# A change to a kernel

A Trainium2 kernel in Tile for eight cores. Each change is traced through the code before it is run; then its result is given, and at the end why.

## The inputs

From the reference program:

~~~python
D_MODEL = 2048
BATCH = 1
SEQ = 512
DEPTH = 1
D_MIX = D_MODEL
D_LRU = D_MIX // 2
D_RWKV = D_MIX - D_LRU
LRU_HEADS = 4
LRU_HEAD_DIM = D_LRU // LRU_HEADS
CONV_WIDTH = 4
LRU_C = 8.0
RWKV_HEAD_DIM = 64
RWKV_HEADS = D_RWKV // RWKV_HEAD_DIM
W_LORA = 64
A_LORA = 64
G_LORA = 160
RWKV_PROJ_W = 3 * D_RWKV + W_LORA + A_LORA + G_LORA
IN_W = 2 * D_LRU + RWKV_PROJ_W
D_FF = -(-8 * D_MODEL // (3 * 256)) * 256
N_MOD = 6
RMS_EPS = 1e-6
GN_EPS = 64e-5
L2_EPS = 1e-12
kernel_name = "hybrid_rglru_rwkv7_adaln_layer"
_IN_SPLITS = [D_LRU, 2 * D_LRU]
_RWKV_SPLITS = [int(s) for s in np.cumsum([D_RWKV, D_RWKV, D_RWKV, W_LORA, A_LORA])]
_first_inputs = setup_float32
~~~

The reference program's inputs, by name, type and shape, before any split over the cores:

~~~text
x: bfloat16 [1, 512, 2048]
c: bfloat16 [1, 2048]
w_ada: bfloat16 [1, 2048, 12288]
b_ada: bfloat16 [1, 12288]
norm_mix_g: bfloat16 [1, 2048]
w_in: bfloat16 [1, 2048, 5408]
conv_w: bfloat16 [1, 4, 1024]
conv_b: bfloat16 [1, 1024]
lru_wa: bfloat16 [1, 4, 256, 256]
lru_ba: bfloat16 [1, 1024]
lru_wx: bfloat16 [1, 4, 256, 256]
lru_bx: bfloat16 [1, 1024]
lru_lambda: bfloat16 [1, 1024]
rwkv_mu: bfloat16 [1, 3360]
rwkv_w0: bfloat16 [1, 1024]
rwkv_w2: bfloat16 [1, 64, 1024]
rwkv_a0: bfloat16 [1, 1024]
rwkv_a2: bfloat16 [1, 64, 1024]
rwkv_g2: bfloat16 [1, 160, 1024]
rwkv_k_k: bfloat16 [1, 1024]
rwkv_k_a: bfloat16 [1, 1024]
rwkv_r_k: bfloat16 [1, 16, 64]
rwkv_ln_g: bfloat16 [1, 1024]
rwkv_ln_b: bfloat16 [1, 1024]
w_out: bfloat16 [1, 2048, 2048]
norm_ffn_g: bfloat16 [1, 2048]
w_gu: bfloat16 [1, 2048, 11264]
w_down: bfloat16 [1, 5632, 2048]
final_norm_g: bfloat16 [2048]
~~~

## The kernel

This version passes the check below. Parts that the changes do not touch are left out, as marked.

~~~python
import concourse.bass as bass
from concourse import mybir
BF = mybir.dt.bfloat16
F32 = mybir.dt.float32
ACT = mybir.ActivationFunctionType
OP = mybir.AluOpType
AX = mybir.AxisListType
R8 = ("core_a", "core_b", "hbm")
GRP = [list(range(8))]
P = 128
T = 512
EXPM = -0.6065306597126334
K = 1024
def input_shard_spec():
    row = (None, R8)
    return {
        "norm_mix_g": row, "norm_ffn_g": row, "final_norm_g": (R8,),
        "conv_b": row, "lru_ba": row, "lru_bx": row, "lru_lambda": row,
        "rwkv_w0": row, "rwkv_a0": row, "rwkv_k_k": row, "rwkv_k_a": row,
        "rwkv_ln_g": row, "rwkv_ln_b": row,
        "conv_w": (None, None, R8), "rwkv_r_k": (None, R8, None),
        "rwkv_w2": (None, None, R8), "rwkv_a2": (None, None, R8), "rwkv_g2": (None, None, R8),
# ... lines 23 to 25 left out
    }
def bc(ap, shape):
    return ap.broadcast_to(shape)
def kernel(tc, ins, outs):
    nc = tc.nc
    v, s, g, pe, sy = nc.vector, nc.scalar, nc.gpsimd, nc.tensor, nc.sync
    ds = bass.ds
    with (
        tc.sbuf_pool(name="big", bufs=1) as big,
        tc.sbuf_pool(name="cst", bufs=1) as cst,
        tc.psum_pool(name="ps", bufs=1) as psp,
    ):
        EN = mybir.EngineType
        ms = tc.manual_schedule(engines={EN.Activation, EN.SP, EN.Pool})
        ms.__enter__()
        cnt = [0]
        def B(i, shape=None, dt=F32):
            cnt[0] += 1
            return psp.tile(shape or [P, 512], dt, name=f"b{i}_{cnt[0]}", offset=i * 2 * K)
        def L(shape, dt, name, off):
            return big.tile(shape, dt, name=name, offset=int(off * K))
# ... lines 47 to 54 left out
        wk = L([P, 16, P], BF, "wk", 73.5)
        wr = L([P, 16, P], BF, "wr", 77.5)
        wv = L([P, 16, P], BF, "wv", 81.5)
        wlru = L([P, 16, P], BF, "wlru", 85.5)
        wgt = L([P, 16, P], BF, "wgt", 89.5)
        ya = L([P, 8, T], BF, "ya", 94)
        yb = L([P, 8, T], BF, "yb", 102)
# ... lines 62 to 64 left out
        idf = cst.tile([P, P], F32, name="idf")
        idb = cst.tile([P, P], BF, name="idb")
        nidb = cst.tile([P, P], BF, name="nidb")
        bdb = cst.tile([P, P], BF, name="bdb")
        cent = cst.tile([P, P], BF, name="cent")
        bd64 = cst.tile([P, P], BF, name="bd64")
        onb = cst.tile([P, P], BF, name="onb")
        onf = cst.tile([P, P], F32, name="onf")
        mk2 = cst.tile([P, 2, P], BF, name="mk2")
        mkn = cst.tile([P, P], BF, name="mkn")
        v.memset(onf[:], 1.0)
        v.memset(onb[:], 1.0)
        g.affine_select(out=idf[:], in_=onf[:], pattern=[[1, P]], compare_op=OP.is_equal, fill=0.0, base=0, channel_multiplier=-1)
        for i, cmp in enumerate((OP.is_gt, OP.is_ge)):
            g.affine_select(out=mk2[:, i], in_=onb[:], pattern=[[1, P]], compare_op=cmp, fill=0.0, base=0, channel_multiplier=-1)
        g.affine_select(out=mkn[:], in_=onb[:], pattern=[[-1, P]], compare_op=OP.is_gt, fill=0.0, base=0, channel_multiplier=1)
        pid = nc.partition_id()
        DEP = mybir.DependencyInfo(mybir.DependencyClass.Sync, mybir.DependencyReason.DATA)
        iname = lambda i: getattr(i, "ins", i).name
        raw = lambda i: getattr(i, "ins", i)
        lds = []
        def ld(dst, src, after=(), depth=3):
            i = sy.dma_start(out=dst, in_=src)
            for a_ in after:
                tc.add_manual_dep(raw(i), iname(a_), DEP, reason="order")
            if len(lds) >= depth:
                tc.add_manual_dep(raw(i), iname(lds[-depth]), DEP, reason="throttle")
            lds.append(i)
            return i
        def ldt(dst, src, **kw):
            return sy.dma_start(out=dst, in_=src)
        tokt = cst.tile([1, 16], F32, name="tokt")
        ntok = [0]
        def token():
            i = g.memset(tokt[:, ntok[0]:ntok[0] + 1], 0.0)
            ntok[0] += 1
            return i
        cT = cst.tile([P, 16], BF, name="cT")
        sy.dma_start(out=cT[:], in_=ins["c"][0].rearrange("(p k) -> p k", k=16))
        nrow = cst.tile([4, P], BF, name="nrow")
# ... lines 105 to 110 left out
        brow = cst.tile([6, 256], BF, name="brow")
        sy.dma_start(out=brow[:], in_=ins["b_ada"][0].rearrange("(m c) -> m c", m=6)[:, ds(pid * 256, 256)])
        xin = ins["x"][0].rearrange("(a p) f -> p a f", p=P)
        row2 = cst.tile([14, P], BF, name="row2")
# ... lines 115 to 121 left out
        win = ins["w_in"][0].rearrange("(k p) c -> p k c", p=P)
        def wload(w_, o_, after=(), n=2):
            e_ = 16 // n
            for q in range(n):
                ld(w_[:, q * e_:(q + 1) * e_], win[:, q * e_:(q + 1) * e_, ds(pid * P + o_, P)], after)
        w2p = cst.tile([P, P], BF, name="w2p")
        a2p = cst.tile([P, P], BF, name="a2p")
        g2a = cst.tile([P, P], BF, name="g2a")
        g2b = cst.tile([P, P], BF, name="g2b")
        row3 = cst.tile([7, P], BF, name="row3")
        wa_ = cst.tile([P, 2, P], BF, name="wa_")
        wx_ = cst.tile([P, 2, P], BF, name="wx_")
        xown = cst.tile([P, 4, 256], BF, name="xown")
        fgb = cst.tile([P, 256], BF, name="fgb")
        gfb = cst.tile([P, 256], BF, name="gfb_b")
# ... lines 137 to 146 left out
        mAK = cst.tile([P, 2, 64], BF, name="mAK")
        mAB = cst.tile([P, 2, 64], BF, name="mAB")
        mPN = cst.tile([P, 64], BF, name="mPN")
        id2 = cst.tile([P, 64], BF, name="id2")
# ... lines 151 to 157 left out
        gne = cst.tile([P, 1], F32, name="gne")
        rme = cst.tile([P, 1], F32, name="rme")
        v.memset(gne[:], 64e-5)
        v.memset(rme[:], 1e-6)
        nhf = cst.tile([P, 1], F32, name="nhf")
        v.memset(nhf[:], -0.5)
        gsa = cst.tile([P, 8, 2, 2], F32, name="gsa")
        shfa = cst.tile([P, 8, 2], BF, name="shfa")
        lo_s = cst.tile([P, 3, 64], BF, name="lo_s")
# ... lines 167 to 169 left out
        def bcast(cx, dst, src, pat, sm):
            inc = cx.remote_dma_broadcast_einops(dst, src, remote_sem=sm, repeat=pat)
            cx.wait_inc(sm, inc, acquire=[dst])
        cs = cst.tile([P, 16], BF, name="cs")
        s.activation(cs[:], cT[:], ACT.Silu)
        s.preload_act_table_set("sigmoid_and_others")
        ssq = cst.tile([64, 2], F32, name="ssq")
        rsx = cst.tile([64, 1], F32, name="rsx")
# ... lines 178 to 193 left out
        col1 = cst.tile([P, 16], F32, name="col1")
# ... lines 195 to 203 left out
        mod4 = cst.tile([P, 2, 2], F32, name="mod4")
        v.tensor_tensor(mod4[:], pa[:, 0:4].rearrange("p (m t) -> p m t", m=2), bada[:, 0:2], OP.add)
        gs = cst.tile([P, 2, 2], F32, name="gs")
# ... lines 207 to 219 left out
        for k in range(16):
            G_ = gsa[:, k // 2, 0, k % 2:k % 2 + 1]
            S_ = gsa[:, k // 2, 1, k % 2:k % 2 + 1]
# ... lines 223 to 225 left out
            else:
                s.activation(o_, xnA[:, :, k], ACT.Identity, bias=S_, scale=G_)
        wa2 = L([P, 16, 4, 256], BF, "wa2", 0)
        rec_cm = tc.sbuf_pool(name="rec", bufs=1)
        rec = rec_cm.__enter__()
        def h1(n):
            return rec.tile([P, T], BF, tag="h1", bufs=10, name=n)
        def R_(shape, dt, n):
            return rec.tile(shape, dt, name=n)
        def l2(n):
            return rec.tile([P, T], F32, tag="l2", bufs=5, name=n)
        prf = cst.tile([P, 24], F32, name="prf")
        pr2 = B(6)
        pe.matmul(pr2[:, 0:14], lhsT=row2[:], rhs=idb[0:14, 0:14], start=True, stop=True)
        v.tensor_copy(prf[:, 0:14], pr2[:, 0:14])
        omu = cst.tile([P, 6], F32, name="omu")
        v.tensor_scalar(omu[:], prf[:, 0:6], -1.0, 1.0, OP.mult, OP.add)
        ka1 = cst.tile([P, 1], F32, name="ka1")
        v.tensor_scalar(ka1[:], prf[:, 7:8], -1.0, 1.0, OP.mult, OP.add)
        def pc(i):
            return prf[:, i:i + 1]
        MU, KK, KA, W0, A0, CW, CB, BA, BX, LAM, LNG, LNB, RKP = 0, 6, 7, 8, 9, 10, 14, 15, 16, 17, 18, 19, 20
        def proj(w_, p_, ks):
            for k in ks:
                pe.matmul(p_[:], lhsT=w_[:, k], rhs=hT[:, k, 2:514], start=k == 0, stop=k == 15)
        def mix(src, i, out, tmp):
            s.activation(tmp[:], src[:], ACT.Identity, scale=omu[:, i:i + 1])
            v.tensor_copy(out[:, 0:1], tmp[:, 0:1])
            v.scalar_tensor_tensor(out[:, 1:T], src[:, 0:T - 1], pc(MU + i), tmp[:, 1:T], OP.mult, OP.add)
        mixA = L([P, T], F32, "mixA", 35)
        mixB = L([P, T], F32, "mixB", 37)
        rn = L([P, T], F32, "rn", 39)
        sw = L([P, T], F32, "sw", 41)
# ... lines 259 to 261 left out
        v.memset(cm[:].rearrange("p (c t) -> p c t", t=64)[:, :, 0:1], 0.0)
        E3p = R_([P, 8, 66], BF, "E3p")
        v.memset(E3p[:, :, 0:1], 1.0)
        v.tensor_copy(hown[:], hT[:, :, ds(pid * 64 + 1, 65)])
        plo = B(0)
# ... lines 267 to 271 left out
        lm2 = L([P, 3, 64], F32, "lm2", 38)
        v.tensor_tensor(lm[:], plo3[:, :, 1:65], bc(omu[:, 3:6].unsqueeze(2), [P, 3, 64]), OP.mult)
        v.tensor_tensor(lm2[:], plo3[:, :, 0:64], bc(prf[:, 3:6].unsqueeze(2), [P, 3, 64]), OP.mult)
        v.tensor_tensor(lm[:], lm[:], lm2[:], OP.add)
        s.activation(lo_s[0:64, 0], lm[0:64, 0], ACT.Tanh)
        s.activation(lo_s[:, 1:3], lm[:, 1:3], ACT.Sigmoid)
        v.tensor_copy(lo_s[64:128, 0], lm[64:128, 0])
        bcast(cc, lo_all[:], lo_s[:], "R p a t -> S p a R t", sem[1])
        t1k = token()
        pk = B(1)
        proj(wk, pk, range(16))
        for q in range(2):
            ld(wv[:, 8 * q:8 * q + 8], win[:, 8 * q:8 * q + 8, ds(pid * P + 4096, P)], (t1k,) if q else ())
        ldt(g2a[:], ins["rwkv_g2"][0][0:128], depth=4)
        ldt(g2b[96:128], ins["rwkv_g2"][0][128:160], depth=5)
        wload(wlru, 0)
        for i, n in enumerate(("conv_b", "lru_ba", "lru_bx", "lru_lambda")):
            ldt(row3[i:i + 1], ins[n][0:1], depth=4 + i)
        ldt(row3[4:5], ins["rwkv_ln_g"][0:1], depth=4)
        ldt(row3[5:6], ins["rwkv_ln_b"][0:1], depth=4)
        ldt(row3[6:7], ins["rwkv_r_k"][0].rearrange("h k -> (h k)").unsqueeze(0), depth=4)
        wload(wr, 2048)
        wload(wgt, 1024)
        ldt(wa_[:], ins["lru_wa"][0, 0].rearrange("(k p) c -> p k c", p=P), depth=4)
        ldt(wx_[:], ins["lru_wx"][0, 0].rearrange("(k p) c -> p k c", p=P), depth=4)
        km = h1("km")
        mix(pk, 1, km, mixA)
        kkr = L([P, T], BF, "kkr", 46)
        v.tensor_scalar(kkr[:], km[:], pc(KK), None, OP.mult)
        sq = L([P, T], BF, "sq", 47)
        v.tensor_tensor(sq[:], kkr[:], kkr[:], OP.mult)
        lo_f = [lo_all[:, i].rearrange("p r t -> p (r t)") for i in range(3)]
        pw, pav = B(2), B(3)
        pe.matmul(pw[:], lhsT=w2p[:], rhs=lo_f[0], start=True, stop=True)
        pe.matmul(pav[:], lhsT=a2p[:], rhs=lo_f[0], start=True, stop=True)
        s.activation(sw[:], pw[:], ACT.Sigmoid, bias=pc(W0))
        av = h1("av")
        s.activation(av[:], pav[:], ACT.Sigmoid, bias=pc(A0))
        s.preload_act_table_set("natural_log_exp_and_others")
        v.tensor_tensor_scan(Gp[:], cm[:], sw[:], 0.0, OP.mult, OP.add)
        psq = B(5)
        pe.matmul(psq[:], lhsT=bdb[:], rhs=sq[:], start=True, stop=True)
        v.tensor_scalar(rn[:], psq[:], 1e-24, None, OP.max)
        s.activation(rn[:], rn[:], ACT.Ln)
        s.activation(rn[:], rn[:], ACT.Exp, scale=-0.5)
        E2 = h1("E2")
        s.activation(E3p[:, :, 1:65], Gp[:].rearrange("p (c t) -> p c t", t=64), ACT.Exp, scale=EXPM)
        s.activation(E2[:], Gp[:], ACT.Exp, scale=-EXPM)
        eG = R_([P, 8], F32, "eG")
        s.activation(eG[:], Gp[:].rearrange("p (c t) -> p c t", t=64)[:, :, 63], ACT.Exp, scale=EXPM)
        c8 = lambda t_: t_[:].rearrange("p (c t) -> p c t", t=64)
        al = h1("al")
        v.tensor_tensor(al[:], kkr[:], rn[:], OP.mult)
        ar = R_([P, 2, 8, 64], BF, "ar")
        bh = h1("bh")
        v.tensor_tensor(bh[:], al[:], av[:], OP.mult)
        v.tensor_tensor(ar[:, 0], c8(al), E3p[:, :, 0:64], OP.mult)
        v.tensor_tensor(bh[:], bh[:], E2[:], OP.mult)
        kp = h1("kp")
        kh = h1("kh")
        g.tensor_scalar(kp[:], av[:], pc(KA), ka1[:], OP.mult, OP.add)
        g.tensor_tensor(kp[:], kp[:], km[:], OP.mult)
        v.tensor_tensor(kh[:], kp[:], E2[:], OP.mult)
        def low(n):
            return tc.high_priority(offset=-n)
        vm = R_([P, T], BF, "vm")
        pv = B(4)
        proj(wv, pv, range(16))
        mix(pv, 2, vm, mixA)
        pg = B(6)
        gT = R_([P, T], BF, "gT")
        with low(100):
            pe.matmul(pg[:], lhsT=g2a[:], rhs=lo_f[1], start=True, stop=False)
            pe.matmul(pg[:], lhsT=g2b[:], rhs=lo_f[2], start=False, stop=True)
        s.copy(gT[:], pg[:])
        AB1 = R_([P, 2, 4, 64], BF, "AB1")
        AK = R_([P, 2, 2, 4, 64], BF, "AK")
        def rot(n):
            return rec.tile([P, 2, 4, 64], BF, tag=n, bufs=2, name=n)
        def tsl(c):
            return slice(c * 64, c * 64 + 64)
        hsl = [slice(0, 64), slice(64, 128)]
        m4 = lambda m_: bc(m_.unsqueeze(1).unsqueeze(1), [P, 2, 4, 64])
        pp4 = lambda p_, w: p_[:, :, w * 256:w * 256 + 256].rearrange("p h (j t) -> p h j t", j=4)
        pPP = B(2, [P, 2, 512])
        PN, PT0 = rot("PN"), R_([P, 2, 4, 64], BF, "PT0")
        def pair(dst, w, lf, rf):
            for j in range(4):
                for a in range(2):
                    c = 2 * j + a
                    for h in range(2):
                        pe.matmul(dst[hsl[a], h, w * 256 + j * 64:w * 256 + j * 64 + 64], lhsT=lf(h, c), rhs=rf(h, c), start=True, stop=True)
        f_al = lambda h, c: ar[hsl[h], 0, c]
        f_rr = lambda h, c: ar[hsl[h], 1, c]
        f_bh = lambda h, c: bh[hsl[h], tsl(c)]
        f_kh = lambda h, c: kh[hsl[h], tsl(c)]
        pair(pPP, 0, f_al, f_bh)
        pair(pPP, 1, f_bh, f_al)
        v.tensor_tensor(PN[:], pp4(pPP, 0), m4(mPN[:]), OP.mult)
        v.tensor_tensor(PT0[:], pp4(pPP, 1), m4(mAB[:, 0]), OP.mult)
        TTb = rot("TTb")
        v.tensor_tensor(TTb[:], PT0[:], m4(id2[:]), OP.add)
        pAK0 = B(0, [P, 2, 512])
        pair(pAK0, 0, f_kh, f_al)
        plru, pr3, pgt, pr = B(7), B(5), B(5), B(6)
        with low(100):
            pe.matmul(pr3[:, 0:7], lhsT=row3[:], rhs=idb[0:7, 0:7], start=True, stop=True)
            v.tensor_copy(prf[:, 14:21], pr3[:, 0:7])
            hb = cst.tile([P, 2], F32, name="hb")
            v.tensor_scalar(hb[:], prf[:, 15:17], 0.5, None, OP.mult)
        with low(200):
            proj(wlru, plru, range(16))
        with low(350):
            proj(wr, pr, range(16))
        with low(500):
            proj(wgt, pgt, range(16))
        uf = l2("uf")
        ub = h1("ub")
        rk, rm, gl = h1("rk"), h1("rm"), R_([P, T], BF, "gl")
        rkb = cst.tile([P, P], BF, name="rkb")
        g.tensor_scalar(rkb[:], bdb[:], pc(RKP), None, OP.mult)
        g.tensor_scalar(gl[:], gT[:], pc(LNG), 0.0, OP.mult, OP.add)
        def conv():
            v.tensor_scalar(uf[:], plru[:], pc(CW + 3), pc(CB), OP.mult, OP.add)
            for k in range(3):
                d = 3 - k
                v.scalar_tensor_tensor(uf[:, d:T], plru[:, 0:T - d], pc(CW + k), uf[:, d:T], OP.mult, OP.add)
        vt = R_([P, 4, P], BF, "vt")
        btok = R_([P, 4, P], BF, "btok")
        ktok = R_([P, 4, P], BF, "ktok")
        RA = R_([P, 4, 2, 2, 64], BF, "RA")
        pTT = B(2, [P, 512])
        pe.matmul(pTT[:], lhsT=idb[:], rhs=TTb[:].rearrange("p h j t -> p (h j t)"), start=True, stop=True, skip_group_check=True)
        PT = PT0
        for st in range(1, 6):
            pPn = B(4)
            pPt = B(3) if st < 5 else None
            for h in range(2):
                for j in range(4):
# ... lines 411 to 413 left out
            if pPt is not None:
                for h in range(2):
                    for j in range(4):
                        o_ = slice((h * 4 + j) * 64, (h * 4 + j) * 64 + 64)
                        for a in range(2):
                            pe.matmul(pPt[hsl[a], o_], lhsT=PN[hsl[a], h, j], rhs=PT[hsl[a], h, j], start=True, stop=True)
            nPN = rot("PN")
            v.tensor_copy(nPN[:].rearrange("p h j t -> p (h j t)"), pPn[:])
            PN = nPN
            if pPt is not None:
                nPT = rot("PT")
                s.copy(nPT[:].rearrange("p h j t -> p (h j t)"), pPt[:])
                PT = nPT
            for h in range(2):
                for j in range(4):
                    o_ = slice((h * 4 + j) * 64, (h * 4 + j) * 64 + 64)
                    for a in range(2):
                        pe.matmul(pTT[hsl[a], o_], lhsT=PN[hsl[a], h, j], rhs=TTb[hsl[a], h, j], start=False, stop=True,
                                  skip_group_check=True)
            TTb = rot("TTb")
            s.copy(TTb[:].rearrange("p h j t -> p (h j t)"), pTT[:])
            if st == 1:
                v.tensor_tensor(AK[:, 0], pp4(pAK0, 0), m4(mAK[:, 0]), OP.mult)
                pbt = B(0)
# ... lines 438 to 441 left out
                for j in range(4):
                    pe.matmul(pbt[:, j * P:(j + 1) * P], lhsT=ar[:, 0, 2 * j:2 * j + 2].rearrange("p c t -> p (c t)"), rhs=idb[:],
                              start=True, stop=True)
                v.tensor_copy(RA[:, :, :, 0], pbt[:].rearrange("p (j h x) -> p j h x", j=4, h=2))
            if st == 2:
# ... lines 447 to 450 left out
                lt = cst.tile([P, 8], F32, name="lt")
# ... lines 452 to 469 left out
                tu_ = token()
            if st == 3:
                pbt = B(0)
                for j in range(4):
                    pe.matmul(pbt[:, j * P:(j + 1) * P], lhsT=kh[:, j * P:(j + 1) * P], rhs=idb[:], start=True, stop=True)
                s.copy(ktok[:].rearrange("p j x -> p (j x)"), pbt[:])
                pak = B(1)
                for j in range(4):
                    for h in range(2):
                        o_ = slice((j * 2 + h) * 64, (j * 2 + h) * 64 + 64)
                        for a in range(2):
                            pe.matmul(pak[hsl[a], o_], lhsT=AK[hsl[a], 0, h, j], rhs=vt[hsl[a], j, h * 64:h * 64 + 64], start=True, stop=True)
                v.tensor_copy(RA[:, :, :, 1], pak[:].rearrange("p (j h x) -> p j h x", j=4, h=2))
            if st == 4:
                mix(pr, 0, rm, mixB)
                v.tensor_tensor(ar[:, 1], c8(rm), E3p[:, :, 1:65], OP.mult)
                g.tensor_tensor(rk[:], rm[:], kp[:], OP.mult)
                cc.wait_inc(sem[2], uinc, acquire=[u_all[:]])
                s.preload_act_table_set("gelu_apprx_tanh_and_others")
        wo_in = ins["w_out"][0].rearrange("(k p) c -> p k c", p=P)
        ld(wout[:, 0:8], wo_in[:, 0:8], (tu_,))
        for m in range(3):
            for q in range(2):
                ld(wa2[:, 8 * q:8 * q + 8, m], wada[:, 8 * q:8 * q + 8, 2 + m, ds(pid * 256, 256)])
        ld(xown[:], xin[:, :, ds(pid * 256, 256)])
        ld(wout[:, 8:16], wo_in[:, 8:16])
        ldt(fgb[:], ins["final_norm_g"].rearrange("(o f) -> o f", o=1).broadcast_to([P, 256]), depth=4)
        ldt(gfb[:], ins["b_ada"][0:1, ds(pid * 256 + 5 * 2048, 256)].broadcast_to([P, 256]), depth=4)
        pX = B(3, [P, 4, 2, 128])
        Xb = R_([P, 4, 2, 2, 64], BF, "Xb")
        for j in range(4):
            for h in range(2):
                for a in range(2):
                    pe.matmul(pX[hsl[a], j, h], lhsT=TTb[hsl[a], h, j], rhs=RA[hsl[a], j, h].rearrange("p w x -> p (w x)"),
                              start=True, stop=True)
        for gi in range(2):
            (s.copy if gi == 0 else v.tensor_copy)(
                Xb[:, 2 * gi:2 * gi + 2].rearrange("p j h w x -> p j h (w x)"), pX[:, 2 * gi:2 * gi + 2])
        pP1 = B(6, [P, 2, 512])
        pair(pP1, 0, f_bh, f_rr)
        pair(pP1, 1, f_kh, f_rr)
        pMN = B(0, [P, 2, 2, 4, 64])
        MT = R_([P, 4, 2, 64], BF, "MT")
        ND = R_([P, 4, 2, 64], F32, "ND")
        RT = R_([P, 4, 2, 64], BF, "RT")
        for j in range(4):
            for h in range(2):
                for a in range(2):
                    W_, XV = Xb[hsl[a], j, h, 0], Xb[hsl[a], j, h, 1]
                    bk, kk_ = btok[hsl[a], j, hsl[h]], ktok[hsl[a], j, hsl[h]]
                    vv = vt[hsl[a], j, hsl[h]]
                    pe.matmul(pMN[hsl[h], a, 0, j], lhsT=W_, rhs=bk, start=True, stop=True)
                    pe.matmul(pMN[hsl[h], a, 1, j], lhsT=bk, rhs=XV, start=True, stop=False)
                    pe.matmul(pMN[hsl[h], a, 1, j], lhsT=kk_, rhs=vv, start=False, stop=True)
        e4 = eG[:].rearrange("p (j a) -> p a j", a=2)
        ja = lambda t_: t_[:].rearrange("p j a x -> p a j x")
        s.copy(ja(MT), pMN[:, :, 0])
        v.tensor_tensor(ja(ND), pMN[:, :, 1], bc(e4.unsqueeze(3), [P, 2, 4, 64]), OP.mult)
        NDc = ND[:].rearrange("p j a x -> p (j a) x")
        MTc = MT[:].rearrange("p j a x -> p (j a) x")
        RTc = RT[:].rearrange("p j a x -> p (j a) x")
        Sb = rec.tile([P, 64], BF, tag="Sb", bufs=8, name="Sb")
        v.tensor_copy(Sb[:], NDc[:, 0])
        DD = cst.tile([P, 8], F32, name="DD")
        v.tensor_tensor(DD[:, 0:7], eG[:, 0:7], eG[:, 1:8], OP.mult)
        def ft(n):
            return rec.tile([P, 64], F32, tag=n, bufs=2, name=n)
        qD = ft("qD")
        v.scalar_tensor_tensor(qD[:], NDc[:, 0], eG[:, 1:2], NDc[:, 1], OP.mult, OP.add)
        Sbs = [None, Sb]
        for c in range(1, 7):
            pS = B(2 + c % 2)
            for h in range(2):
                pe.matmul(pS[hsl[h], 0:64], lhsT=MTc[hsl[h], c], rhs=Sb[hsl[h]], start=True, stop=True)
            Sb = rec.tile([P, 64], BF, tag="Sb", bufs=8, name="Sb")
            Sbs.append(Sb)
            if c < 6:
                ee = ft("ee")
                v.scalar_tensor_tensor(ee[:], qD[:], eG[:, c + 1:c + 2], NDc[:, c + 1], OP.mult, OP.add)
            v.scalar_tensor_tensor(Sb[:], pS[:, 0:64], eG[:, c:c + 1], qD[:], OP.mult, OP.add)
            if c < 6:
                qD = ft("qD")
                v.scalar_tensor_tensor(qD[:], pS[:, 0:64], DD[:, c:c + 1], ee[:], OP.mult, OP.add)
            if c == 1:
                v.tensor_tensor(AB1[:], pp4(pP1, 0), m4(mAB[:, 1]), OP.mult)
                pRT = B(0, [P, 2, 512])
                for j in range(4):
                    for h in range(2):
                        for a in range(2):
                            pe.matmul(pRT[hsl[h], a, j * 64:j * 64 + 64], lhsT=Xb[hsl[a], j, h, 0], rhs=AB1[hsl[a], h, j], start=True, stop=True)
                v.tensor_tensor(ja(RT), pRT[:, :, 0:256].rearrange("p a (j t) -> p a j t", j=4),
                                ar[:, 1].rearrange("p (j a) t -> p a j t", a=2), OP.add)
                v.tensor_tensor(AK[:, 1], pp4(pP1, 1), m4(mAK[:, 1]), OP.mult)
        ysq = h1("ysq")
        rs = R_([P, T], F32, "rs")
        t1 = R_([P, T], F32, "t1")
        ybo = R_([P, T], BF, "ybo")
        bvg = R_([P, T], F32, "bvg")
        pY = B(6, [P, 2, 512])
        def ylocal():
            for j in range(4):
                js = slice(j * 64, j * 64 + 64)
                for h in range(2):
                    for a in range(2):
                        pe.matmul(pY[hsl[h], a, js], lhsT=vt[hsl[a], j, hsl[h]], rhs=AK[hsl[a], 1, h, j],
                                  start=j == 0, stop=False, skip_group_check=True)
                        pe.matmul(pY[hsl[h], a, js], lhsT=Xb[hsl[a], j, h, 1], rhs=AB1[hsl[a], h, j],
                                  start=False, stop=False, skip_group_check=True)
            fence.append(v.tensor_copy(fsc[:], pY[:, 1, 255:256]))
        fence = []
        fsc = cst.tile([P, 1], F32, name="fsc")
        def ystate(cs_):
            for c in cs_:
                a, j = c % 2, c // 2
                for h in range(2):
                    i_ = pe.matmul(pY[hsl[h], a, j * 64:j * 64 + 64], lhsT=Sbs[c][hsl[h]], rhs=RTc[hsl[h], c], start=False,
                                   stop=True, skip_group_check=True)
                    tc.add_manual_dep(raw(i_), iname(fence[0]), DEP, reason="row tiles share a bank")
        def gn(hf):
            hs = slice(hf * 256, hf * 256 + 256)
            yv = pY[:, :, hf * 128:hf * 128 + 128].rearrange("p a (j t) -> p j a t", t=64)
            r4 = lambda t_: t_[:, hs].rearrange("p (j a t) -> p j a t", a=2, t=64)
            s.activation(r4(ysq), yv, ACT.Square)
            pvr = B(1 - hf)
            pe.matmul(pvr[:, 0:256], lhsT=bd64[:], rhs=ysq[:, hs], start=True, stop=True)
            v.tensor_tensor(r4(t1), yv, r4(gl), OP.mult)
            s.activation(rs[:, hs], pvr[:, 0:256], ACT.Ln, bias=gne[:])
            s.activation(rs[:, hs], rs[:, hs], ACT.Exp, scale=-0.5)
            v.tensor_tensor(t1[:, hs], t1[:, hs], rs[:, hs], OP.mult)
            v.tensor_tensor(ybo[:, hs], t1[:, hs], bvg[:, hs], OP.add)
# ... lines 600 to 605 left out
        rg, ig, aa, m2 = l2("rg"), l2("ig"), l2("aa"), l2("m2")
        s.activation(rg[:], pgr[:], ACT.Tanh, bias=hb[:, 0:1], scale=0.5)
        s.activation(ge[:], pgt[:], ACT.Gelu_apprx_tanh)
        for k in range(2):
            pe.matmul(pgi[:], lhsT=wx_[:, k], rhs=up[:, k], start=k == 0, stop=k == 1)
        s.activation(ig[:], pgi[:], ACT.Tanh, bias=hb[:, 1:2], scale=0.5)
        s.preload_act_table_set("natural_log_exp_and_others")
        s.activation(m2[:], rg[:], ACT.Exp, scale=lt[:, 7:8], bias=lt[:, 7:8])
# ... lines 614 to 618 left out
        s.activation(m2[:], m2[:], ACT.Exp, scale=0.5)
        with low(100):
            pbo = B(0)
            pe.matmul(pbo[:], lhsT=rkb[:], rhs=rk[:], start=True, stop=True)
            v.tensor_tensor(bvg[:], pbo[:], vm[:], OP.mult)
            v.scalar_tensor_tensor(bvg[:], bvg[:], pc(LNB), gT[:], OP.add, OP.mult)
# ... lines 625 to 633 left out
        def send(dst, src, sm):
            sends.append((sm, cc.remote_dma_broadcast_einops(dst, src, remote_sem=sm, repeat="R p t -> S p R t"), dst))
# ... lines 636 to 644 left out
        mod6 = cst.tile([P, 3, 2], F32, name="mod6")
        v.tensor_tensor(mod6[:], pm[:, 0:6].rearrange("p (m t) -> p m t", m=3), bada[:, 2:5], OP.add)
        shf = cst.tile([P, 2], BF, name="shf")
        v.tensor_copy(shf[:], mod6[:, 1])
        Gf = cst.tile([P, 2], F32, name="Gf")
# ... lines 650 to 659 left out
        def gload(dst, o_, n):
            for q in range(2):
                src = guin[:, 8 * q:8 * q + 8, ds(pid * 704 + o_, n)]
                ld(dst[:, 8 * q:8 * q + 8], src if n <= P else src.rearrange("p k (m c) -> p k m c", c=P))
        UP = 5632
# ... lines 665 to 671 left out
        gload(wguB[:, :, 6], 512, P)
        ld(wa2[:, :, 3], wada[:, :, 5, ds(pid * 256, 256)])
        def gw(m, k):
            return wguA[:, k, m] if m < 4 else wguB[:, k, m - 4]
# ... lines 676 to 680 left out
        ssg = cst.tile([8, T], F32, name="ssg")
        ssl = cst.tile([1, T], F32, name="ssl")
# ... lines 683 to 686 left out
        for t in range(2):
            for q in range(4):
                pe.transpose(pxo[:, t, q * P:(q + 1) * P], xown[:, q, t * P:(t + 1) * P], idb[:])
        xoT = rec.tile([P, 2, 512], BF, name="xoT")
        s.copy(xoT[:], pxo[:])
        po = [B(4), B(3)]
        for t in range(2):
            for k in range(8):
                pe.matmul(po[t][:], lhsT=wout[:, k, t * P:(t + 1) * P], rhs=ya[:, k], start=k == 0, stop=False, skip_group_check=True)
        v.tensor_copy(z_all[:, :, :, 1], shfa[:])
        toks = []
        for hf in range(2):
            hs = slice(hf * 256, hf * 256 + 256)
            for t in range(2):
                for k in range(8):
                    pe.matmul(po[t][:, hs], lhsT=wout[:, 8 + k, t * P:(t + 1) * P], rhs=yb[:, k, hs], start=False, stop=k == 7,
                              skip_group_check=True)
                v.scalar_tensor_tensor(x2T[:, t, hs], po[t][:, hs], mod6[:, 0, t:t + 1], xoT[:, t, hs], OP.mult, OP.add)
                s.activation(sqz[:, t, hs], x2T[:, t, hs], ACT.Square)
                v.tensor_scalar(zz[:, t, hs], x2T[:, t, hs], Gf[:, t:t + 1], None, OP.mult)
            bcast(cc, z_all[:, :, :, 2 + hf * 256:258 + hf * 256], zz[:, :, hs], "R p t s -> S p R t s", sem[hf])
            toks.append(token())
            pss = B(5)
            for t in range(2):
                pe.matmul(pss[:, 0:256], lhsT=onb[:], rhs=sqz[:, t, hs], start=t == 0, stop=t == 1)
            s.copy(ssl[0:1, hs], pss[0:1, 0:256])
            bcast(cc, ssg[0:8, hs], ssl[0:1, hs], "R p t -> S (R p) t", sem[2 + hf])
        cz.__exit__(None, None, None)
        pgf = B(2)
        for k in range(16):
            pe.matmul(pgf[:, 0:256], lhsT=bc(cs[:, k:k + 1], [P, P]), rhs=wa2[:, k, 3], start=k == 0, stop=k == 15)
        gfc = cst.tile([P, 256], F32, name="gfc")
        v.tensor_tensor(gfc[:], pgf[:, 0:256], gfb[:], OP.add)
        wd = L([P, 8, 5, 256], BF, "wd", 0)
        wdh = L([P, 4, 256], BF, "wdh", 20)
        x2k = L([P, 4, 256], F32, "x2k", 22)
        wdin = ins["w_down"][0].rearrange("(r q) f -> r q f", r=8)
        wdp = wdin.rearrange("(a b) q f -> b q a f", b=2)
        for b in range(2):
# ... lines 726 to 731 left out
        act_all = ffn.tile([P, 8, 5, T], BF, name="act_all")
        act_h = ffn.tile([P, 9, T], BF, name="act_h")
# ... lines 734 to 736 left out
        shb = cst.tile([P, 11], F32, name="shb")
        banks = [(6, 7), (2, 3), (4, 5)]
        bi = [0]
        def ftile(dt, n, bufs=2):
            return ffn.tile([P, 256], dt, tag=n, bufs=bufs, name=n)
        def rstd(h2):
            hs2 = slice(h2 * 256, h2 * 256 + 256)
            prs = B(h2)
            pe.matmul(prs[:, 0:256], lhsT=onf[0:8], rhs=ssg[0:8, hs2], start=True, stop=True)
            s.preload_act_table_set("natural_log_exp_and_others")
            s.activation(rsb[:, hs2], prs[:, 0:256], ACT.Ln, scale=1.0 / 2048, bias=rme[:])
            s.activation(rsb[:, hs2], rsb[:, hs2], ACT.Exp, scale=-0.5)
        def gu(m, hf, bk):
            p_ = B(bk)
            r_ = slice(1, 258) if hf == 0 else slice(258, 514)
            n = 257 if hf == 0 else 256
            for k in range(16):
                pe.matmul(p_[:, 0:n], lhsT=gw(m, k), rhs=z_all[:, k // 2, k % 2, r_], start=k == 0, stop=k == 15)
            if hf == 0:
                s.copy(shb[:, m:m + 1], p_[:, 0:1])
                return p_[:, 1:257]
            return p_[:, 0:256]
        for hf in range(2):
            hs = slice(hf * 256, hf * 256 + 256)
            inc = 0
            for i in range(6):
# ... lines 763 to 765 left out
                if i == 0:
                    pgx = gu(0, hf, bk[0])
                    gp_, up_ = pgx[0:64], pgx[64:128]
                    gb, ub_ = shb[0:64, 0:1], shb[64:128, 0:1]
                    if hf == 0:
                        rstd(0)
                else:
                    mg, mu_ = ((1, 3), (2, 4), (8, 5), (9, 6), (10, 7))[i - 1]
                    pg_, pu_ = gu(mg, hf, bk[0]), gu(mu_, hf, bk[1])
                    gp_, up_ = pg_, pu_
                    gb, ub_ = shb[:, mg:mg + 1], shb[:, mu_:mu_ + 1]
                if hf == 0 and i == 4:
                    rstd(1)
                tg = ftile(F32, "tg")
                v.tensor_tensor(tg[0:n], gp_, rsb[0:n, hs], OP.mult)
                sg = ftile(F32, "sg")
                s.activation(sg[0:n], tg[0:n], ACT.Silu, bias=gb)
                tu = ftile(F32, "tu")
                ac = ftile(BF, "ac", 4)
                if i == 0:
# ... lines 786 to 789 left out
                    for b in range(2):
                        inc += cc.remote_dma_broadcast_einops(act_h[64 * b:64 * b + 64, 1 - b:9 - b, hs], ac[0:64],
                                                              remote_sem=sem[hf], repeat="R p t -> S p R t")
                else:
                    v.tensor_tensor(tu[:], up_, rsb[:, hs], OP.mult)
                    v.scalar_tensor_tensor(ac[:], tu[:], ub_, sg[:], OP.add, OP.mult)
                    inc += cc.remote_dma_broadcast_einops(act_all[:, :, i - 1, hs], ac[:], remote_sem=sem[hf],
                                                          repeat="R p t -> S p R t")
            cc.wait_inc(sem[hf], inc, acquire=[act_all[:, :, :, hs], act_h[:, :, hs]])
        ca.__exit__(None, None, None)
        for t in range(2):
# ... lines 801 to 805 left out
        ots = [L([P, 8, 256], BF, f"ot{q}", 64.5 + 4 * q) for q in range(4)]
        cf = tc.collective(replica_groups=GRP, shared_outs=[x3_all[:]], sems=4)
        cc = cf.__enter__()
        sem = list(cc.sems)
        oin = outs[0][0].rearrange("(q p) f -> p q f", p=P)
        ms.__exit__(None, None, None)
        ms = tc.manual_schedule(engines={EN.Activation, EN.SP, EN.Pool, EN.DVE})
        ms.__enter__()
        s.preload_act_table_set("natural_log_exp_and_others")
        for q in range(4):
            pd = B(2 + q)
            qs = slice(q * P, (q + 1) * P)
            n_ = 0
            for r in range(1, 8, 2):
                pe.matmul(pd[:, 0:256], lhsT=act_h[:, r, qs], rhs=wdh[:, r // 2], start=n_ == 0, stop=False)
                n_ += 1
            for i in range(5):
                for r in range(8):
                    pe.matmul(pd[:, 0:256], lhsT=act_all[:, r, i, qs], rhs=wd[:, r, i], start=False, stop=(i == 4 and r == 7))
            x3 = ffn.tile([P, 256], F32, tag="x3", bufs=2, name="x3")
            v.tensor_tensor(x3[:], pd[:, 0:256], gfc[:], OP.mult)
            v.tensor_tensor(x3[:], x3[:], x2k[:, q], OP.add)
            pay = ffn.tile([P, 129], F32, tag="pay", bufs=2, name="pay")
            jk = ffn.tile([P, 256], BF, tag="jk", bufs=2, name="jk")
# ... lines 830 to 832 left out
            sr = ffn.tile([P, 1], F32, tag="sr", bufs=2, name="sr")
# ... lines 834 to 845 left out
        cf.__exit__(None, None, None)
        ms.__exit__(None, None, None)
        ffn_cm.__exit__(None, None, None)
~~~

## The check

Each version is built for the chip and then run in the instruction-level simulator with its race detector on. The run must end, and the outputs must be finite and agree with the reference within bounds. A version can fail by a data race, a semaphore race, a deadlock, NaN or inf, wrong values, a read of memory that it has not written, or a refusal by the build. The simulator fills memory that was never written with NaN and refuses most reads of bytes that still belong to an earlier tile. Tile gives a tile its slot at its first write; tiles of one tag take their slots in the order in which the code first writes them, while other ready work may be reordered; a deadlock over slots is found when the kernel is built. The race detector takes semaphore waits and drains, with what follows from them, as order. Queue order serves between TensorE's matmuls and transposes, except in the row-tile case below; on another engine it does not order a compute instruction's write after an earlier compute instruction's read, whatever the distance. It also counts as data races, when nothing orders them, two engines on one PSUM bank and 32-partition quadrant, reads included; two matmuls from different row tiles of one tiling mode into one bank and quadrant; and two Pool instructions in which different Q7 cores both read or both write the same 16 partitions, the cores being counted from each operand's start partition. A wait on an engine's compute instruction covers its earlier compute instructions. Most reads of SBUF or PSUM bytes last written under another tensor's name are refused, padding included.

## Change 1, to the kernel above

~~~diff
--- before.py
+++ after.py
@@ -36,7 +36,7 @@
         tc.psum_pool(name="ps", bufs=1) as psp,
     ):
         EN = mybir.EngineType
-        ms = tc.manual_schedule(engines={EN.Activation, EN.SP, EN.Pool})
+        ms = tc.manual_schedule(engines={EN.Activation, EN.SP, EN.Pool, EN.PE})
         ms.__enter__()
         cnt = [0]
         def B(i, shape=None, dt=F32):
@@ -280,6 +280,16 @@
         t1k = token()
         pk = B(1)
         proj(wk, pk, range(16))
+        pv = B(4)
+        proj(wv, pv, range(8))
+        fq = []
+        def fill(n):
+            for _ in range(n):
+                if fq:
+                    fq.pop(0)()
+        def bg(w_, p_):
+            for k in range(16):
+                fq.append(lambda k=k: proj(w_, p_, (k,)))
         for q in range(2):
             ld(wv[:, 8 * q:8 * q + 8], win[:, 8 * q:8 * q + 8, ds(pid * P + 4096, P)], (t1k,) if q else ())
         ldt(g2a[:], ins["rwkv_g2"][0][0:128], depth=4)
@@ -302,6 +312,8 @@
         v.tensor_tensor(sq[:], kkr[:], kkr[:], OP.mult)
         lo_f = [lo_all[:, i].rearrange("p r t -> p (r t)") for i in range(3)]
         pw, pav = B(2), B(3)
+        psq = B(5)
+        pe.matmul(psq[:], lhsT=bdb[:], rhs=sq[:], start=True, stop=True)
         pe.matmul(pw[:], lhsT=w2p[:], rhs=lo_f[0], start=True, stop=True)
         pe.matmul(pav[:], lhsT=a2p[:], rhs=lo_f[0], start=True, stop=True)
         s.activation(sw[:], pw[:], ACT.Sigmoid, bias=pc(W0))
@@ -309,8 +321,6 @@
         s.activation(av[:], pav[:], ACT.Sigmoid, bias=pc(A0))
         s.preload_act_table_set("natural_log_exp_and_others")
         v.tensor_tensor_scan(Gp[:], cm[:], sw[:], 0.0, OP.mult, OP.add)
-        psq = B(5)
-        pe.matmul(psq[:], lhsT=bdb[:], rhs=sq[:], start=True, stop=True)
         v.tensor_scalar(rn[:], psq[:], 1e-24, None, OP.max)
         s.activation(rn[:], rn[:], ACT.Ln)
         s.activation(rn[:], rn[:], ACT.Exp, scale=-0.5)
@@ -335,14 +345,12 @@
         def low(n):
             return tc.high_priority(offset=-n)
         vm = R_([P, T], BF, "vm")
-        pv = B(4)
-        proj(wv, pv, range(16))
+        proj(wv, pv, range(8, 16))
         mix(pv, 2, vm, mixA)
         pg = B(6)
         gT = R_([P, T], BF, "gT")
-        with low(100):
-            pe.matmul(pg[:], lhsT=g2a[:], rhs=lo_f[1], start=True, stop=False)
-            pe.matmul(pg[:], lhsT=g2b[:], rhs=lo_f[2], start=False, stop=True)
+        pe.matmul(pg[:], lhsT=g2a[:], rhs=lo_f[1], start=True, stop=False)
+        pe.matmul(pg[:], lhsT=g2b[:], rhs=lo_f[2], start=False, stop=True)
         s.copy(gT[:], pg[:])
         AB1 = R_([P, 2, 4, 64], BF, "AB1")
         AK = R_([P, 2, 2, 4, 64], BF, "AK")
@@ -374,17 +382,13 @@
         pAK0 = B(0, [P, 2, 512])
         pair(pAK0, 0, f_kh, f_al)
         plru, pr3, pgt, pr = B(7), B(5), B(5), B(6)
-        with low(100):
-            pe.matmul(pr3[:, 0:7], lhsT=row3[:], rhs=idb[0:7, 0:7], start=True, stop=True)
-            v.tensor_copy(prf[:, 14:21], pr3[:, 0:7])
-            hb = cst.tile([P, 2], F32, name="hb")
-            v.tensor_scalar(hb[:], prf[:, 15:17], 0.5, None, OP.mult)
-        with low(200):
-            proj(wlru, plru, range(16))
-        with low(350):
-            proj(wr, pr, range(16))
-        with low(500):
-            proj(wgt, pgt, range(16))
+        pe.matmul(pr3[:, 0:7], lhsT=row3[:], rhs=idb[0:7, 0:7], start=True, stop=True)
+        v.tensor_copy(prf[:, 14:21], pr3[:, 0:7])
+        hb = cst.tile([P, 2], F32, name="hb")
+        v.tensor_scalar(hb[:], prf[:, 15:17], 0.5, None, OP.mult)
+        bg(wlru, plru)
+        bg(wr, pr)
+        bg(wgt, pgt)
         uf = l2("uf")
         ub = h1("ub")
         rk, rm, gl = h1("rk"), h1("rm"), R_([P, T], BF, "gl")
@@ -400,6 +404,7 @@
         btok = R_([P, 4, P], BF, "btok")
         ktok = R_([P, 4, P], BF, "ktok")
         RA = R_([P, 4, 2, 2, 64], BF, "RA")
+        fill(4)
         pTT = B(2, [P, 512])
         pe.matmul(pTT[:], lhsT=idb[:], rhs=TTb[:].rearrange("p h j t -> p (h j t)"), start=True, stop=True, skip_group_check=True)
         PT = PT0
@@ -417,6 +422,7 @@
                         o_ = slice((h * 4 + j) * 64, (h * 4 + j) * 64 + 64)
                         for a in range(2):
                             pe.matmul(pPt[hsl[a], o_], lhsT=PN[hsl[a], h, j], rhs=PT[hsl[a], h, j], start=True, stop=True)
+            fill(4)
             nPN = rot("PN")
             v.tensor_copy(nPN[:].rearrange("p h j t -> p (h j t)"), pPn[:])
             PN = nPN
@@ -481,9 +487,6 @@
                             pe.matmul(pak[hsl[a], o_], lhsT=AK[hsl[a], 0, h, j], rhs=vt[hsl[a], j, h * 64:h * 64 + 64], start=True, stop=True)
                 v.tensor_copy(RA[:, :, :, 1], pak[:].rearrange("p (j h x) -> p j h x", j=4, h=2))
             if st == 4:
-                mix(pr, 0, rm, mixB)
-                v.tensor_tensor(ar[:, 1], c8(rm), E3p[:, :, 1:65], OP.mult)
-                g.tensor_tensor(rk[:], rm[:], kp[:], OP.mult)
                 cc.wait_inc(sem[2], uinc, acquire=[u_all[:]])
                 s.preload_act_table_set("gelu_apprx_tanh_and_others")
         wo_in = ins["w_out"][0].rearrange("(k p) c -> p k c", p=P)
@@ -505,9 +508,7 @@
         for gi in range(2):
             (s.copy if gi == 0 else v.tensor_copy)(
                 Xb[:, 2 * gi:2 * gi + 2].rearrange("p j h w x -> p j h (w x)"), pX[:, 2 * gi:2 * gi + 2])
-        pP1 = B(6, [P, 2, 512])
-        pair(pP1, 0, f_bh, f_rr)
-        pair(pP1, 1, f_kh, f_rr)
+        fill(8)
         pMN = B(0, [P, 2, 2, 4, 64])
         MT = R_([P, 4, 2, 64], BF, "MT")
         ND = R_([P, 4, 2, 64], F32, "ND")
@@ -521,10 +522,14 @@
                     pe.matmul(pMN[hsl[h], a, 0, j], lhsT=W_, rhs=bk, start=True, stop=True)
                     pe.matmul(pMN[hsl[h], a, 1, j], lhsT=bk, rhs=XV, start=True, stop=False)
                     pe.matmul(pMN[hsl[h], a, 1, j], lhsT=kk_, rhs=vv, start=False, stop=True)
+        fill(4)
         e4 = eG[:].rearrange("p (j a) -> p a j", a=2)
         ja = lambda t_: t_[:].rearrange("p j a x -> p a j x")
         s.copy(ja(MT), pMN[:, :, 0])
         v.tensor_tensor(ja(ND), pMN[:, :, 1], bc(e4.unsqueeze(3), [P, 2, 4, 64]), OP.mult)
+        mix(pr, 0, rm, mixB)
+        v.tensor_tensor(ar[:, 1], c8(rm), E3p[:, :, 1:65], OP.mult)
+        g.tensor_tensor(rk[:], rm[:], kp[:], OP.mult)
         NDc = ND[:].rearrange("p j a x -> p (j a) x")
         MTc = MT[:].rearrange("p j a x -> p (j a) x")
         RTc = RT[:].rearrange("p j a x -> p (j a) x")
@@ -539,6 +544,8 @@
         Sbs = [None, Sb]
         for c in range(1, 7):
             pS = B(2 + c % 2)
+            if c > 1:
+                fill(2)
             for h in range(2):
                 pe.matmul(pS[hsl[h], 0:64], lhsT=MTc[hsl[h], c], rhs=Sb[hsl[h]], start=True, stop=True)
             Sb = rec.tile([P, 64], BF, tag="Sb", bufs=8, name="Sb")
@@ -550,7 +557,10 @@
             if c < 6:
                 qD = ft("qD")
                 v.scalar_tensor_tensor(qD[:], pS[:, 0:64], DD[:, c:c + 1], ee[:], OP.mult, OP.add)
-            if c == 1:
+            if c == 2:
+                pP1 = B(6, [P, 2, 512])
+                pair(pP1, 0, f_bh, f_rr)
+                pair(pP1, 1, f_kh, f_rr)
                 v.tensor_tensor(AB1[:], pp4(pP1, 0), m4(mAB[:, 1]), OP.mult)
                 pRT = B(0, [P, 2, 512])
                 for j in range(4):
@@ -560,6 +570,7 @@
                 v.tensor_tensor(ja(RT), pRT[:, :, 0:256].rearrange("p a (j t) -> p a j t", j=4),
                                 ar[:, 1].rearrange("p (j a) t -> p a j t", a=2), OP.add)
                 v.tensor_tensor(AK[:, 1], pp4(pP1, 1), m4(mAK[:, 1]), OP.mult)
+        fill(100)
         ysq = h1("ysq")
         rs = R_([P, T], F32, "rs")
         t1 = R_([P, T], F32, "t1")
@@ -712,11 +723,6 @@
             s.copy(ssl[0:1, hs], pss[0:1, 0:256])
             bcast(cc, ssg[0:8, hs], ssl[0:1, hs], "R p t -> S (R p) t", sem[2 + hf])
         cz.__exit__(None, None, None)
-        pgf = B(2)
-        for k in range(16):
-            pe.matmul(pgf[:, 0:256], lhsT=bc(cs[:, k:k + 1], [P, P]), rhs=wa2[:, k, 3], start=k == 0, stop=k == 15)
-        gfc = cst.tile([P, 256], F32, name="gfc")
-        v.tensor_tensor(gfc[:], pgf[:, 0:256], gfb[:], OP.add)
         wd = L([P, 8, 5, 256], BF, "wd", 0)
         wdh = L([P, 4, 256], BF, "wdh", 20)
         x2k = L([P, 4, 256], F32, "x2k", 22)
@@ -776,6 +782,12 @@
                     gb, ub_ = shb[:, mg:mg + 1], shb[:, mu_:mu_ + 1]
                 if hf == 0 and i == 4:
                     rstd(1)
+                if hf == 0 and i == 5:
+                    pgf = B(0)
+                    for k in range(16):
+                        pe.matmul(pgf[:, 0:256], lhsT=bc(cs[:, k:k + 1], [P, P]), rhs=wa2[:, k, 3], start=k == 0, stop=k == 15)
+                    gfc = cst.tile([P, 256], F32, name="gfc")
+                    v.tensor_tensor(gfc[:], pgf[:, 0:256], gfb[:], OP.add)
                 tg = ftile(F32, "tg")
                 v.tensor_tensor(tg[0:n], gp_, rsb[0:n, hs], OP.mult)
                 sg = ftile(F32, "sg")
@@ -809,7 +821,7 @@
         sem = list(cc.sems)
         oin = outs[0][0].rearrange("(q p) f -> p q f", p=P)
         ms.__exit__(None, None, None)
-        ms = tc.manual_schedule(engines={EN.Activation, EN.SP, EN.Pool, EN.DVE})
+        ms = tc.manual_schedule(engines={EN.Activation, EN.SP, EN.Pool, EN.PE, EN.DVE})
         ms.__enter__()
         s.preload_act_table_set("natural_log_exp_and_others")
         for q in range(4):
~~~

### Trace

1. The hunks, in order.
 - The manual schedule gains `EN.PE`.
 - After `proj(wk, ...)`: `pv = B(4)`, `proj(wv, pv, range(8))`, and the queue helpers `fill` and `bg`. It touches bank 4 and `wv` at 81.5 KiB.
 - `psq` (bank 5) moves ahead of the `pw` and `pav` matmuls.
 - The second half of `wv` stays at the old place as `range(8, 16)`.
 - The `pg` matmuls (bank 6) and `pr3` (bank 5) lose `low`. The `wlru`, `wr` and `wgt` projections become 48 queued closures for banks 7, 6 and 5.
 - `fill(4)` is added before `pTT` and once in each `st` trip; `mix(pr, ...)` and its two followers leave `st == 4`.
 - `pP1` (banks 6 and 7) moves to `c == 2`, and `fill(8)` takes its place.
 - `fill(4)` follows the `pMN` loops, and `mix(pr, ...)` lands below it.
 - `fill(2)` runs for `c > 1`; the AB1/RT/AK block moves from `c == 1` to `c == 2`; `fill(100)` follows the loop.
 - `pgf` moves from bank 2 before `wd` to bank 0 at `hf == 0, i == 5`.
 - The last schedule also gains `EN.PE`.

2. Who writes `wv` before `proj(wv, pv, range(8))`? At k=0 the matmul has `lhsT=w_[:, k]`, so it reads `wv[:, 0]`; k=3 reads `wv[:, 3]` and k=7 reads `wv[:, 7]`. The printed writer is `ld(wv[:, 8 * q:8 * q + 8], win[...ds(pid * P + 4096, P)], ...)`. Trip q=0 writes k=0..7 and q=1 writes k=8..15. Both stand below the new projection, after the definitions of `fill` and `bg`.

3. Could that DMA still supply the data? Dependencies are taken from the order in which accesses are traced. Here the matmul is traced first, so against the q=0 load it is an earlier read: the load must follow it, not feed it. PE is now manually scheduled, so the eight matmuls stand at this place in its queue. The q=0 load has no `t1k`, but starting early does not turn a later write into the source of an earlier read. The two trips cover all sixteen k indices, so the printed code treats this as the whole load of `wv`; no earlier load of it is printed. The bytes at 81.5 to 85.5 KiB are therefore either unwritten or still carry an earlier tile's name. Either is a read that the check refuses. This is a finding.

4. Does the rest of the `pv` group hold? k=0 has `start`, k=15 has `stop`, and `range(8, 16)` continues with no start. The matmuls between go to banks 5, 2 and 3, so no `first_mm` on bank 4 clears the bits. The Trainium skill's page on PSUM says that `first_mm` clears one bank over the written quadrants; the split group itself is sound. Its first half alone has bad operands.

5. Does moving `psq` break a source? `sq` is written just above by `v.tensor_tensor(sq[:], kkr[:], kkr[:], OP.mult)`, and `bdb` is a constant already used by the old matmul. Bank 5 is read by the `rn` operation before `pr3` is written. That place closes.

6. Are the queued projections complete when they are read? Entries 1-16 are `wlru`, 17-32 `wr`, 33-48 `wgt`.
 - Before the loop: 4 popped. Trip st=1: 8. st=2: 12. st=3: 16. st=4: 20. st=5: 24.
 - `fill(8)` gives 32, the next `fill(4)` gives 36.
 - c=2..6 gives 10 more, 46; `fill(100)` takes the last 2.
 `mix(pr, ...)` follows 36 entries, so `wr` is complete. `gT` has been copied from bank 6 before `pr` starts there. `pgt` is finished by `fill(100)`, before the printed Gelu read.

7. What of `plru`? `conv()` reads all of `plru`, and its call is in left-out lines. The token `tu_` is taken at the end of the `st == 2` block and `uinc` is waited at `st == 4`; the st=3 and st=4 blocks are printed without a call. This places the call most likely at st=2, when only 12 of 16 matmuls have been traced. The convolution would then read a partial sum over 1536 of 2048 input channels. The call being unseen, this ranks as strongly indicated rather than certain.

8. Does the later `pP1` order hold? At c=2 it follows `mix(pr, ...)`, which has read bank 6, and `ar[:, 1]`, which has been written for `f_rr`. Bank 7 held `plru`, whose wr successors use bank 6 only. `pRT` on bank 0 follows the readers of `pMN` in banks 0 and 1. `AB1`, `RT` and `AK[:, 1]` are used later by `ylocal` and `ystate`. The move closes on these accesses.

9. Does the moved `pgf` still find `wa2`? `wa2` is 16 × 4 × 256 × 2 = 32768 bytes from 0. `wd` is 8 × 5 × 256 × 2 = 20480 bytes from 0, `wdh` starts at 20 KiB and `x2k` at 22 KiB. For k=0, `wa2[:, 0, 3]` lies at bytes 1536 to 2047, inside `wd`; for k=9 it is at 19968 to 20479, also inside; k=15 at 32256 is outside. The read now stands after the `wd` tile and the left-out lines that presumably load it. Whether those loads are made to wait for this later read rests on left-out lines and slot release, so it is a second possible stale read. Bank 0 itself was last used by `rstd(0)`, read by the Ln before.

10. Weighing. The first certain fault is step 3: eight matmuls consume `wv` before its traced load. It is met first in program order and does not depend on timing. The `wa2` read and the partial `plru` sum come later. A build-time stall over the unwritten tile's slot is a smaller alternative. The forecast is a refused read of memory not yet written, or of another tile's bytes.

Verdict before the run: it reads memory that it has not written, or goes out of bounds (chance of passing: 3 in 100).

### Result

The version read memory that it had not written, or went out of bounds.

~~~text
concourse.bass_interp.WorkerFailure: Worker process crashed during simulation: 1 (exit code 1), 2 (exit code 1), 3 (exit code 1), 4 (exit code 1), 5 (exit code 1), 6 (exit code 1), 7 (exit code 1), 8 (exit code 1)
Worker 1 raised RuntimeError: Attempt to read data for sbuf tensor wv_115 (id: 16) accessed memory that's uninitialized
(The other workers' errors are in this exception's `raised`, and on stderr.)
~~~

## Trying a fix

Step 3 found this fault: Worker 1's uninitialized tensor `wv_115` is `wv`, read by `range(8)` before its load. Its `ld` loop must be traced first. Step 7's likely partial `plru` read is mended too: `fill(12)` before `pTT` gives 16 entries by st=1.

~~~diff
--- before.py
+++ after.py
@@ -281,4 +281,6 @@
         pk = B(1)
         proj(wk, pk, range(16))
+        for q in range(2):
+            ld(wv[:, 8 * q:8 * q + 8], win[:, 8 * q:8 * q + 8, ds(pid * P + 4096, P)], (t1k,) if q else ())
         pv = B(4)
         proj(wv, pv, range(8))
@@ -291,6 +293,4 @@
             for k in range(16):
                 fq.append(lambda k=k: proj(w_, p_, (k,)))
-        for q in range(2):
-            ld(wv[:, 8 * q:8 * q + 8], win[:, 8 * q:8 * q + 8, ds(pid * P + 4096, P)], (t1k,) if q else ())
         ldt(g2a[:], ins["rwkv_g2"][0][0:128], depth=4)
         ldt(g2b[96:128], ins["rwkv_g2"][0][128:160], depth=5)
@@ -405,5 +405,5 @@
         ktok = R_([P, 4, P], BF, "ktok")
         RA = R_([P, 4, 2, 2, 64], BF, "RA")
-        fill(4)
+        fill(12)
         pTT = B(2, [P, 512])
         pe.matmul(pTT[:], lhsT=idb[:], rhs=TTb[:].rearrange("p h j t -> p (h j t)"), start=True, stop=True, skip_group_check=True)
~~~

The first half of `wv` now has its load as source, and the order of loads is unchanged. Entries reach 16 in st=1 and 32 in st=5, so bank 5 stays free of `wgt` until `fill(8)`. The late `wa2` read should hold, since the first write of `wd` waits for the last use of `wa2`. Placements in left-out lines, `wout` against `mixB` above all, could still bring a stall; a pass is likelier than not. Chance of passing: 70 in 100.

The patched version passed the check.

The run confirms that the moved `ld` loop gives the early matmuls their source; the patched version was not run on a chip. This cures the fault and keeps the hoisted projection. `fill(12)` guesses at the left-out `conv()` call, and no run tested it alone. It gives up part of the spread: all 48 entries are gone at c=3, so the `fill(2)` calls at c=4 to 6 and `fill(100)` pop none.

## Why change 1 failed

The deciding rule comes from the language itself: Tile derives dependencies from the order in which accesses are traced, so a read traced above a load never waits for that load. Before the change, the whole `proj(wv, pv, range(16))` stood below the loop, and that placement protected it.

A chip would be harmed too: the matmuls would multiply whatever bytes lay in SBUF, and `range(8, 16)` would add to that sum (chip not run).

The trace in hindsight. The forecast before the first run was right, for the right cause; steps 2 and 3 decided it. The pops of step 6 agree on a recount. Step 7 rested on the left-out `conv()` call: if it stands at st=2, only 4+4+4=12 of 16 `wlru` matmuls precede it. The patched version has 12+4=16 already at st=1, so it passes without showing whether that second fault was real. Step 9 left open whether the loads of `wd` wait for the late `pgf` read of `wa2`. For overlapping tiles placed by offset, the first write of the later tile waits for the last use of the earlier one, wherever that use stands in the code. The patched version leaves that read where change 1 put it and passes in the simulator.

To carry over. When a matmul is hoisted in a Tile kernel, check that the load of each operand slice is still written above it in the code. When a projection is split into queued pieces, count the pieces popped before its accumulator is read.
